# A change to a kernel

A Trainium2 kernel in Tile for eight cores. Each change is traced through the code before it is run; then its result is given, and at the end why.

## The inputs

From the reference program:

~~~python
D_MODEL = 1024
BATCH = 1
SEQ = 1024
DEPTH = 2
GRID_W = 64
CTX_LEN = 256
D_MIX = D_MODEL
D_RET = D_MIX // 2
D_RWKV = D_MIX - D_RET
HEAD_DIM = 64
N_RET_HEADS = D_RET // HEAD_DIM
N_RWKV_HEADS = D_RWKV // HEAD_DIM
RET_CHUNK = 128
LORA_W = 64
LORA_A = 64
SHIFT_K = 3
D_SHIFT = 3 * D_RWKV + LORA_W + LORA_A
D_IN = 4 * D_RET + D_SHIFT + D_RWKV
ROPE_BASE = 10000.0
NORM_EPS = 1e-6
RWKV_GN_EPS = 64e-5
IN_SPLITS = [D_RET, 2 * D_RET, 3 * D_RET, 4 * D_RET, 4 * D_RET + D_SHIFT]
RWKV_SPLITS = [D_RWKV, 2 * D_RWKV, 3 * D_RWKV, 3 * D_RWKV + LORA_W]
kernel_name = 'hymba_retention_rwkv7_prefix_dit'
~~~

The reference program's inputs, by name, type and shape, before any split over the cores:

~~~text
x: bfloat16 [1, 1024, 1024]
c: bfloat16 [1, 1024]
ctx: bfloat16 [1, 256, 1024]
c_ctx: bfloat16 [1024]
norm_w: bfloat16 [2, 1024]
w_mod: bfloat16 [2, 1024, 3072]
b_mod: bfloat16 [2, 3072]
w_in: bfloat16 [2, 1024, 4224]
ret_log_gamma: bfloat16 [2, 2, 8]
ret_norm_w: bfloat16 [2, 512]
rwkv_shift_w: bfloat16 [2, 3, 1664]
rwkv_w0: bfloat16 [2, 2, 512]
rwkv_w2: bfloat16 [2, 2, 64, 512]
rwkv_a0: bfloat16 [2, 2, 512]
rwkv_a2: bfloat16 [2, 2, 64, 512]
rwkv_k_k: bfloat16 [2, 512]
rwkv_k_a: bfloat16 [2, 512]
rwkv_r_k: bfloat16 [2, 8, 64]
rwkv_ln_w: bfloat16 [2, 512]
rwkv_ln_b: bfloat16 [2, 512]
w_out: bfloat16 [2, 1024, 1024]
final_norm_w: bfloat16 [1024]
~~~

## The kernel

This version passes the check below. Parts that the changes do not touch are left out, as marked.

~~~python
import math
import ml_dtypes
import numpy as np
import concourse.bass as bass
from concourse import mybir
from concourse.kernels.custom_comms.mesh import (
    tile_mesh_allgather_device,
    tile_mesh_alltoall_device,
)
BF = mybir.dt.bfloat16
F32 = mybir.dt.float32
ACT = mybir.ActivationFunctionType
OP = mybir.AluOpType
ALL = ("core_a", "core_b", "hbm")
GROUPS = [list(range(8))]
L = 2
NCH = 20
DECAY = -0.5 * math.exp(-0.5)
def input_shard_spec():
    return {
        "x": (None, ALL, None),
        "ctx": (None, ALL, None),
# ... lines 23 to 46 left out
    rot = np.zeros((128, 128))
# ... lines 48 to 57 left out
    def two(f, b=None):
        return np.concatenate([f, f if b is None else b], 0).astype(np.float64)
# ... lines 60 to 100 left out
    rope = np.stack([np.cos(ang), np.sin(ang)], 1).astype(ml_dtypes.bfloat16)
    return cst, off, fc, foff, rope
def kernel(tc, ins, outs):
# ... lines 104 to 113 left out
    ) as pa, tc.psum_pool(name="pb", bufs=2) as pb, tc.psum_pool(name="pz", bufs=2) as pz:
        def A(dt=F32):
            return pa.tile([128, 512 if dt == F32 else 1024], dt, name="A", tag="A")
        def B(dt=F32):
            return pb.tile([128, 512 if dt == F32 else 1024], dt, name="B", tag="B")
        def Zt():
            return pz.tile([128, 512], F32, name="Z", tag="Z")
        mm = nc.tensor.matmul
        V, S, G = nc.vector, nc.scalar, nc.gpsimd
        load = {"a": 0.0, "v": 0.0}
        box = {}
        def cost(e, n):
            load[e] += 60 + 1.04 * n if e == "v" else 80 + 0.83 * n
        def evac(o, i, n=512, e=None):
            if e is None:
                e = "a" if load["a"] <= load["v"] else "v"
            cost(e, n)
            if e == "a":
                return S.copy(o, i)
            return V.tensor_copy(o, i)
        def sync_after(a, b):
            tc.add_manual_dep(a.ins, b.ins.name, mybir.DependencyInfo(mybir.DependencyClass.Sync, mybir.DependencyReason.DATA), reason="order")
        def after(a, b):
            tc.add_manual_dep(a.ins, b.ins.name, mybir.DependencyInfo(mybir.DependencyClass.NoSync, mybir.DependencyReason.DATA), reason="order")
        cst = cp.tile([128, cst_np.shape[1]], BF, name="cst")
        r0t = cp.tile([30, 128], BF, name="r0t")
        rows = cp.tile([36, 128], BF, name="rows")
        crow = cp.tile([16, 128], BF, name="crow")
        wm = cp.tile([128, L, 8, 384], BF, name="wm", tag="wo")
        xs = cp.tile([128, 1024], BF, name="xs", tag="xs")
        cs_ = cp.tile([32, 1024], BF, name="cs_", tag="cs_")
        SD, GD, AD = nc.sync.dma_start, nc.gpsimd.dma_start, nc.scalar.dma_start
# ... lines 146 to 155 left out
        wi, wo = [None] * L, [None] * L
        blocks = {3: None, 2: (2048, 2560), 1: (1536, 3712), 4: (1024, 3072), 0: (0, 512)}
        def load_wi(l, js, dep=None):
            if wi[l] is None:
                wi[l] = cp.tile([128, 8, 640], BF, name=f"wi{l}", tag="wi")
            src = ins["w_in"][l, :, :].rearrange("(k p) n -> p k n", p=128)
            for j in js:
                if j == 3:
                    SD(out=wi[l][:, :, 384:512], in_=src[:, :, 3584:3712])
                    continue
                for h, base in enumerate(blocks[j]):
                    b = 128 * j + 64 * h
                    x = SD(out=wi[l][:, :, b : b + 64], in_=src[:, :, bass.ds(pid * 64 + base, 64)])
                    if dep is not None:
                        sync_after(x, dep)
        def load_wo(l, dep=None):
            wo[l] = cp.tile([128, 8, 1024], BF, name=f"wo{l}", tag="wo")
            for h in range(2):
                x = SD(out=wo[l][64 * h : 64 * h + 64],
                   in_=ins["w_out"][l, 512 * h : 512 * h + 512, :].rearrange("(r p) n -> p r n", p=64))
                if dep is not None:
                    sync_after(x, dep)
        V.memset(rows[:], 0.0)
        sw = ins["rwkv_shift_w"]
        def both(v, src):
            GD(out=rows[2 * v : 2 * v + 2, :].rearrange("p (d f) -> p d f", d=2),
               in_=src.unsqueeze(1).to_broadcast([2, 2, 64]))
        w2 = cp.tile([65, L, 128], BF, name="w2")
        xb = cp.tile([128, L, 128], BF, name="xb")
        lgb = cp.tile([128, 4], BF, name="lgb")
# ... lines 186 to 204 left out
        def C(k, p0=0, p1=128):
            return cst[p0:p1, CO[k][0] : CO[k][1]]
        ident = C("id")
        def const(v, name):
            t = cp.tile([128, 1], F32, name=name)
            V.memset(t[:], v)
            return t
# ... lines 212 to 215 left out
        one1 = cp.tile([128, 128], BF, name="one1")
        V.memset(one1[:], 1.0 / 1024)
        cth = cp.tile([16, 128], F32, name="cth")
        csl = cp.tile([16, 128], BF, name="csl")
        S.activation(cth[:], crow[:], ACT.Tanh, scale=0.5)
        ch_ = cp.tile([16, 128], F32, name="ch_")
# ... lines 222 to 225 left out
        cT = cp.tile([128, 16], BF, name="cT")
# ... lines 227 to 229 left out
        vec0 = cp.tile([128, 30], F32, name="vec0")
        V.tensor_copy(vec0[:], pst2[:, 0:30])
        md, scl, shb = [None] * L, [None] * L, [None] * L
        def adaln(l):
            mds = cp.tile([128, 3, 2], F32, name=f"mds{l}")
# ... lines 235 to 241 left out
            m = cp.tile([128, 8, 6], F32, name=f"md{l}")
# ... lines 243 to 246 left out
            scl[l] = cp.tile([128, 8, 2], F32, name=f"scl{l}")
# ... lines 248 to 250 left out
            shb[l] = cp.tile([128, 8, 2], BF, name=f"shb{l}")
            V.tensor_copy(shb[l][:], md[l][:, 0:8, :])
        adaln(0)
        xT = cp.tile([128, 8, 160], F32, name="xT")
        hsC = cp.tile([128, 8, 32], BF, name="hsC")
        hsA = cp.tile([128, 8, 64], BF, name="hsA")
        hsB = cp.tile([128, 8, 64], BF, name="hsB")
        hC = cp.tile([128, 8, 8, 32], BF, name="hC")
        hA = cp.tile([128, 8, 8, 64], BF, name="hA")
        hB = cp.tile([128, 8, 8, 64], BF, name="hB")
        rsx = cp.tile([128, 160], F32, name="rsx")
        b3 = cp.tile([128, 2], F32, name="b3")
        hx = cp.tile([128, 160], BF, name="hx")
        W = 1283
        xP = wp.tile([128, W], BF, name="xP")
        def new_u():
            box["u"] = wp.tile([128, 8, 160], F32, name="u", tag="KR")
            box["sqx"] = wp.tile([128, 8, 160], BF, name="sqx", tag="qk")
# ... lines 269 to 278 left out
        def lnexp():
            return S.preload_act_table_set("natural_log_exp_and_others")
        def warm(n, rhs):
            p = Zt()
            for _ in range(n):
                mm(p[:], lhsT=one1[:], rhs=rhs, start=True, stop=True)
        def norm_x(t0):
            p = B()
            for k in range(8):
                mm(p[:, t0:160], lhsT=one1[:], rhs=box["sqx"][:, k, t0:160], start=(k == 0), stop=(k == 7))
            S.activation(rsx[:, t0:160], p[:, t0:160], ACT.Ln, bias=eps6[:])
            S.activation(rsx[:, t0:160], rsx[:, t0:160], ACT.Exp, scale=-0.5)
        def gathers(*triples):
            with tc.collective(replica_groups=GROUPS, shared_outs=[o for o, _, _ in triples], sems=len(triples)) as cc:
                incs = [cc.remote_dma_broadcast_einops(o, i, remote_sem=sem, repeat=pat)
                        for (o, i, pat), sem in zip(triples, cc.sems)]
                for (o, _, _), inc, sem in zip(triples, incs, cc.sems):
                    cc.wait_inc(sem, inc, acquire=[o])
        def scale_u(l, j):
            S.mul(box["u"][:, j, 32:160], xT[:, j, 32:160], scl[l][:, j, 0:1])
            G.tensor_scalar(box["u"][:, j, 0:32], xT[:, j, 0:32], scl[l][:, j, 1:2], None, OP.mult)
        def norm_h(l):
            norm_x(0)
            if l == 0:
                x = V.tensor_tensor(box["u"][:], xT[:], rsx[:].unsqueeze(1).to_broadcast([128, 8, 160]), OP.mult)
                after(x, box["mds"])
            def mul(dst, a, b):
                if l == 0:
                    d = 1 if a == 0 else 0
                    return V.tensor_tensor(dst[:], box["u"][:, :, a:b], scl[l][:, :, d : d + 1].to_broadcast([128, 8, b - a]), OP.mult)
                return V.tensor_tensor(dst[:], box["u"][:, :, a:b], rsx[:, a:b].unsqueeze(1).to_broadcast([128, 8, b - a]), OP.mult)
# ... lines 310 to 335 left out
        fc = cp.tile([128, fc_np.shape[1]], BF, name="fc")
        late.append(SD(out=fc[:], in_=d_fc[:]))
        rope = cp.tile([128, 2, 1024], BF, name="rope")
        late.append(SD(out=rope[:], in_=d_rope[:]))
        late.append(SD(out=wm[:, 1], in_=ins["w_mod"][1, :, :].rearrange("(k p) n -> p k n", p=128)))
        def FC(k, p0=0, p1=128):
            return fc[p0:p1, FO[k][0] : FO[k][1]]
        dummy = cp.tile([128, 1], BF, name="dummy")
        gate_op = G.tensor_copy(dummy[:], hsB[:, 7, 63:64])
        rkP = wp.tile([128, W], BF, name="rkP")
        vP = wp.tile([128, W], BF, name="vP")
        addT = wp.tile([128, 1280], BF, name="addT")
        gate = wp.tile([128, 1280], BF, name="gate")
        txw = wp.tile([65, 1280], BF, name="txw")
        XTE = wp.tile([128, NCH, 80], BF, name="XTE")
        X2F = wp.tile([128, NCH, 80], BF, name="X2F")
        O1 = wp.tile([128, NCH, 64], BF, name="O1")
        O2 = wp.tile([128, NCH, 64], BF, name="O2")
        Y1 = wp.tile([128, NCH, 64], BF, name="Y1")
        ZN = wp.tile([128, NCH, 64], BF, name="ZN")
        mixT = wp.tile([128, 8, 160], BF, name="mixT")
        got = wp.tile([128, 8, 160], BF, name="got")
# ... lines 358 to 362 left out
        vec = cp.tile([128, 36], F32, name="vec")
        with tc.issue_after(last_h.ins):
            V.tensor_copy(vec[:], pst[:, 0:36])
        lg = cp.tile([128, 4], F32, name="lg")
        lgd = cp.tile([128, 2], F32, name="lgd")
        T = []
        def tables(l):
            t = {}
            def mk(name, shape, dt=BF):
                t[name] = cp.tile(shape, dt, name=f"{name}_{l}")
                return t[name]
            def v(i):
                return vec[:, 2 * i + l : 2 * i + l + 1]
            def vs(b, i):
                return vec[:, b + 3 * l + i : b + 3 * l + i + 1]
            drk, dx, dv = mk("drk", [128, 3, 128]), mk("dx", [128, 3, 128]), mk("dv", [128, 3, 128])
            hv = mk("hv", [128, 4], F32)
            X = V if l == 0 else G
# ... lines 381 to 394 left out
        with tc.issue_after(gate_op.ins), tc.issue_after(last_h.ins):
            G.memset(txw[64:65, :], 1.0)
            tables(0)
            G.tensor_copy(XTE[:, :, 64:80], C("e16").unsqueeze(1).to_broadcast([128, NCH, 16]))
            for t in (O1, O2, Y1):
                G.memset(t[:], 0.0)
            G.memset(addT[0:64, :], 0.0)
# ... lines 402 to 406 left out
        def ret_tables(l):
            t = T[l]
            def mk(name, shape, dt=BF):
                t[name] = cp.tile(shape, dt, name=f"{name}_{l}")
                return t[name]
            lf, lb = lg[:, 2 * l : 2 * l + 1], lg[:, 2 * l + 1 : 2 * l + 2]
            dm, d2 = mk("dm", [128, 128]), cp.tile([128, 2, 128], F32, name="d2", tag="d2")
            r = [S.activation(d2[:, 0], FC("relf"), ACT.Exp, scale=lf), S.activation(d2[:, 1], FC("relb"), ACT.Exp, scale=lb)]
            G.tensor_tensor(d2[:, 0], d2[:, 0], FC("mf"), OP.mult)
            G.tensor_tensor(d2[:, 1], d2[:, 1], FC("mb"), OP.mult)
            G.tensor_tensor(dm[:], d2[:, 0], d2[:, 1], OP.add)
            qd = mk("qd", [64, 2, 128])
            r.append(S.activation(qd[:, 0], FC("qf", 0, 64), ACT.Exp, scale=lf[0:64]))
            r.append(S.activation(qd[:, 1], FC("qb", 0, 64), ACT.Exp, scale=lb[0:64]))
            kd = mk("kd", [128, 2], F32)
            r.append(S.activation(kd[:, 0:1], FC("kf"), ACT.Exp, scale=lf))
            r.append(S.activation(kd[:, 1:2], FC("kb"), ACT.Exp, scale=lb))
            G.tensor_scalar(kd[:], kd[:], 0.125, None, OP.mult)
            cd = mk("cd", [128, 1], F32)
            r.append(S.activation(cd[:], FC("c"), ACT.Exp, scale=lgd[:, l : l + 1]))
            return r
        free = [f"s{i}" for i in range(16)]
        held = {}
        def flat(name):
            tag = free.pop(0)
            o = wp.tile([128, 1280], BF, name=name, tag=tag)
            held[name] = tag
            return o
        def mat(name):
            tag = free.pop(0)
            held[name] = tag
            return wp.tile([128, NCH, 64], BF, name=name, tag=tag)
        def drop(*names):
            for n in names:
                free.append(held.pop(n))
        SEGS = [(0, 256), (256, 512), (768, 512)]
        CG = [(0, 4), (4, 8), (12, 8)]
        def bc(k, n, w=64):
            return C(k).unsqueeze(1).to_broadcast([128, n, w])
        def chv(x):
            return x[:].rearrange("p (c t) -> p c t", t=64)
        def layer(l):
            t = T[l]
            last = l == L - 1
            def vv(i):
                return vec[:, 2 * i + l : 2 * i + l + 1]
            bia = wp.tile([128, 5, 2], F32, name="bia")
            def bias(j):
                p = B()
                for k in range(8):
                    mm(p[:, 0:2], lhsT=wi[l][:, k, j * 128 : j * 128 + 128], rhs=shb[l][:, k, :], start=(k == 0), stop=(k == 7))
                V.tensor_copy(bia[:, j], p[:, 0:2])
            def steps(j, fin, which=(0, 1, 2)):
                for i in which:
                    h, n = ((hC, 256), (hA, 512), (hB, 512))[i]
                    p = B()
                    for k in range(8):
                        mm(p[:, 0:n], lhsT=wi[l][:, k, j * 128 : j * 128 + 128], rhs=h[:, :, k, :],
                           start=(k == 0), stop=(k == 7))
                        if k == 7:
                            fin(i, p[:, 0:n].rearrange("p (r f) -> p r f", r=8), n,
                                bia[:, j, (1 if i == 0 else 0) : (2 if i == 0 else 1)])
                        yield
            def gemm(j, fin, which=(0, 1, 2)):
                for _ in steps(j, fin, which):
                    pass
            queue = []
            def fill(n):
                for _ in range(n):
                    while queue:
                        try:
                            next(queue[0])
                            break
                        except StopIteration:
                            queue.pop(0)
            def view(tile, i, c0, l0):
                if i == 0:
                    return tile[:, c0 : c0 + 256].rearrange("p (r f) -> p r f", r=8)
                return tile[:, l0 : l0 + 1024].rearrange("p (r f) -> p r f", r=8)[:, :, 64 * (i - 1) : 64 * i]
            def to_buf(dst, c0, l0, engs):
                def fin(i, p, n, b):
                    cost(engs[i], n)
                    if engs[i] == "v":
                        box["ev"] = V.tensor_scalar(view(dst, i, c0, l0), p, b, None, OP.add)
                    else:
                        box["ev"] = S.activation(view(dst, i, c0, l0), p, ACT.Identity, bias=b)
                return fin
            def convs(seg, *args):
                tok0, n = seg
                b = tok0 + (1 if tok0 < 256 else 2)
                for tap in range(3):
                    for ps, p0, lhs, c0, src, r0, rev in args:
                        w = src[r0 : r0 + 64, b + tap - 1 : b + tap - 1 + n].rearrange("p (c t) -> p c t", t=64)
                        if rev:
                            w = w[:, :, ::-1]
                        mm(ps[p0 : p0 + 64, 0:n], lhsT=lhs[r0 : r0 + 64, tap, c0 : c0 + 64], rhs=w,
                           start=(tap == 0), stop=(tap == 2))
            def prod(Lf, Rf, fin, n=64, add=None, f=()):
                groups = CG if n <= 64 else [(5 * i, 5) for i in range(4)] if n <= 100 else [(4 * i, 4) for i in range(5)]
                for gi, (c0, per) in enumerate(groups):
                    p = A()
                    if add is not None:
                        mm(p[:, 0 : per * n], lhsT=ident, rhs=add(c0, per), start=True, stop=False)
                    for i in range(per):
                        for d in range(2):
                            q = slice(64 * d, 64 * d + 64)
                            o = p[q, i * n : i * n + n]
                            rr = Rf(c0 + i, d, q)
                            if len(rr.shape) == 3:
                                o = o.rearrange("p (a b) -> p a b", a=rr.shape[1])
                            mm(o, lhsT=Lf(c0 + i, d, q), rhs=rr, start=add is None, stop=add is None or i == per - 1)
                    fin(c0, per, p[:, 0 : per * n].rearrange("p (c t) -> p c t", t=n))
                    fill(f[gi] if gi < len(f) else 0)
            def M(x):
                return lambda c, d, q: x[q, c]
            def into(o, e=None):
                return lambda c0, n, p: evac(o[:, c0 : c0 + n], p, 64 * n, e)
            def P(o, Lm, Rm, e=None):
                prod(M(Lm), M(Rm), into(o, e))
                return o
            def mask(o, k, sl=None):
                def fin(c0, n, p):
                    cost("v", 64 * n)
                    V.tensor_tensor(o[:, c0 : c0 + n], p, bc(k, n), OP.mult)
                return fin
            tanhs = []
            e1x = wp.tile([128, NCH, 65], BF, name="e1x", tag="e1x")
            V.memset(e1x[:, :, 0:1], 1.0)
            tha = flat("tha")
            for sg in SEGS:
                a, n = sg
                p, pa2 = A(), A()
                convs(sg, (p, 0, t["dx"], 0, xP, 0, False), (pa2, 0, t["dx"], 0, xP, 64, False),
                      (pa2, 64, t["dx"], 64, xP, 64, True))
                tanhs.append(S.activation(txw[0:64, a : a + n], p[0:64, 0:n], ACT.Tanh))
                tanhs.append(S.activation(tha[:, a : a + n], pa2[:, 0:n], ACT.Tanh, scale=0.5, bias=t["hv"][:, 2:3]))
            lw = flat("lw")[:].rearrange("p (a b) -> p a b", b=128)
            for a, n in SEGS:
                p = A()
                for i in range(n // 128):
                    mm(p[:, i * 128 : i * 128 + 128], lhsT=txw[:, a + i * 128 : a + i * 128 + 128], rhs=w2[:, l], start=True, stop=True)
                thz = wp.tile([128, 512], F32, name="thz", tag="f", bufs=3)
                tanhs.append(S.activation(thz[:, 0:n], p[:, 0:n], ACT.Tanh, scale=0.5))
                V.tensor_scalar(lw[:, a // 128 : (a + n) // 128].rearrange("p a b -> p (a b)"), thz[:, 0:n], 1.0, None, OP.add)
            bias(2)
            gemm(2, to_buf(rkP, 1, 258, "vvv"), (0,))
            if l == 0:
                load_wi(0, [1, 4, 0], dep=box["ev"])
            gemm(2, to_buf(rkP, 1, 258, "vvv"), (1, 2))
            if l == 0:
                for x in late:
                    sync_after(x, box["ev"])
            else:
                load_wo(l, dep=box["ev"])
            ei = flat("ei")
            pc_ = wp.tile([128, NCH], F32, name="pcd")
            for a, n in SEGS:
                p = A()
                for i in range(n // 128):
                    c = a // 128 + i
                    mm(p[0:64, i * 128 : i * 128 + 128], lhsT=lw[:, c, 0:64], rhs=C("tif"), start=True, stop=True)
                    mm(p[64:128, i * 128 : i * 128 + 128], lhsT=lw[:, c, 64:128], rhs=C("tib"), start=True, stop=True)
                pv = p[:, 0:n].rearrange("p (c t) -> p c t", t=64)
                cs = slice(a // 64, (a + n) // 64)
                tanhs.append(S.activation(e1x[:, cs, 1:65], pv, ACT.Exp, scale=DECAY))
                tanhs.append(S.activation(ei[:, a : a + n], p[:, 0:n], ACT.Exp, scale=-DECAY))
                tanhs.append(S.activation(pc_[:, cs], pv[:, :, 63], ACT.Exp, scale=DECAY))
            drop("lw")
            k2, r2 = flat("k2"), flat("r2")
            sq = flat("sq")
            for sg in SEGS:
                a, n = sg
                pk, pr = A(), A()
                convs(sg, (pk, 0, t["drk"], 0, rkP, 64, False), (pr, 64, t["drk"], 64, rkP, 0, True),
                      (pk, 64, t["drk"], 64, rkP, 64, True), (pr, 0, t["drk"], 0, rkP, 0, False))
                V.tensor_copy(k2[:, a : a + n], pk[:, 0:n])
                S.activation(sq[:, a : a + n], pk[:, 0:n], ACT.Square, scale=vv(1))
                evac(r2[:, a : a + n], pr[:, 0:n], n, "v" if a == 256 else "a")
            pl_ = lnexp()
            for x in tanhs:
                after(pl_, x)
            with tc.issue_after(pl_.ins):
                rn = flat("rn")
                for a, n in SEGS:
                    p = A()
                    mm(p[:, 0:n], lhsT=C("ob"), rhs=sq[:, a : a + n], start=True, stop=True)
                    lnt = wp.tile([128, 512], F32, name="lnt", tag="f", bufs=3)
                    S.activation(lnt[:, 0:n], p[:, 0:n], ACT.Ln, scale=float(2.0**20))
                    S.activation(rn[:, a : a + n], lnt[:, 0:n], ACT.Exp, scale=-0.5, bias=b10[:])
            bias(4)
            gemm(4, to_buf(vP, 1, 258, "aaa"))
            bias(0)
            bias(1)
            qk = wp.tile([128, 1280], BF, name="qk", tag="qk")
            gh = wp.tile([128, 1280], BF, name="gh")
            def fin_gate(i, p, n, b):
                c0, w = (0, 256) if i == 0 else (256 + 512 * (i - 1), 512)
                box["gl"] = S.activation(view(gh, i, 0, 256), p, ACT.Identity, bias=b)
            def silu(lo, hi):
                n = hi - lo
                gm = wp.tile([128, 512], BF, name="gm", tag="gm", bufs=2)
                e = wp.tile([128, 512], F32, name="ge", tag="f", bufs=3)
                G.tensor_scalar(gm[:, 0:n], gh[:, lo:hi], -80.0, None, OP.max)
                S.activation(e[:, 0:n], gm[:, 0:n], ACT.Exp, scale=-1.0)
                S.activation(e[:, 0:n], e[:, 0:n], ACT.Ln, bias=1.0)
                S.activation(gm[:, 0:n], e[:, 0:n], ACT.Exp, scale=-1.0)
                G.tensor_tensor(gate[:, lo:hi], gh[:, lo:hi], gm[:, 0:n], OP.mult)
            gemm(0, to_buf(qk, 0, 256, "aaa"), (0,))
            if not last:
                gemm(1, fin_gate, (0,))
            queue.append(steps(0, to_buf(qk, 0, 256, "aaa"), (1, 2)))
            queue.append(steps(1, fin_gate, (1, 2)))
            fill(4)
            vPr = wp.tile([64, W], BF, name="vPr", tag="vPr")
            G.tensor_copy(vPr[:], vP[64:128, ::-1])
            aa, kap = tha, rn
            V.tensor_scalar(aa[:], tha[:], 0.5, 0.5, OP.mult, OP.add)
            kt = mat("kt")
            km = kt[:].rearrange("p c t -> p (c t)")
            V.tensor_scalar(km, aa[:], vv(2), t["hv"][:, 3:4], OP.mult, OP.add)
            V.tensor_tensor(km, km, k2[:], OP.mult)
            KR = wp.tile([128, NCH, 2, 64], BF, name="KR", tag="KR")
# ... lines 629 to 631 left out
            for (a, n), (c0, nc_) in zip(SEGS, CG):
                s_ = slice(a, a + n)
                c_ = slice(c0, c0 + nc_)
                V.tensor_scalar(rn[:, s_], rn[:, s_], 1e12, vv(1), OP.min, OP.mult)
                V.tensor_tensor(kap[:, s_], rn[:, s_], k2[:, s_], OP.mult)
# ... lines 637 to 642 left out
            G.tensor_tensor(dg[:], bc("i2", NCH), pc_[:].unsqueeze(2).to_broadcast([128, NCH, 64]), OP.mult)
            rk = flat("rk")
            G.tensor_tensor(rk[0:64], r2[0:64], k2[0:64], OP.mult)
            drop("rn", "sq", "tha", "ei", "r2", "k2")
            if l == 0:
                with tc.issue_after(pl_.ins):
                    ret_tables(0)
                    ret_tables(1)
            def kr0(c, d, q):
                return KR[q, c, 0]
            def kr(c, d, q):
                return KR[q, c].rearrange("p a b -> p (a b)")
            load["a"] = load["v"] = 0.0
            XN, Ar = mat("XN"), mat("Ar")
            BT, HT = mat("BT"), mat("HT")
            XT = XTE[:, :, 0:64]
            BG = wp.tile([128, NCH, 2, 64], BF, name="BG")
            BH, GT = BG[:, :, 0, :], BG[:, :, 1, :]
            def fin_two(o1, m1, o2, m2):
                def fin(c0, n, p):
                    cost("v", 64 * n)
                    V.tensor_tensor(o1[:, c0 : c0 + n], p[:, :, 0:64], bc(m1, n), OP.mult)
                    evac(o2[:, c0 : c0 + n], p[:, :, 64:128], 64 * n, "a")
                    G.tensor_tensor(o2[:, c0 : c0 + n], o2[:, c0 : c0 + n], bc(m2, n), OP.mult)
                return fin
            def fin_a(c0, n, p):
                cost("v", 64 * n)
                V.tensor_tensor(XN[:, c0 : c0 + n], p, bc("mxn", n), OP.mult)
                evac(Ar[:, c0 : c0 + n], p, 64 * n, "a")
            def small(o):
                return lambda c0, n, p: evac(o[:, c0 : c0 + n], p, 16 * n)
            prod(kr0, M(bt), fin_a)
            prod(M(bt), kr, fin_two(XT, "mxt", GT, "mi"), n=128)
            S1 = wp.tile([128, NCH, 16], BF, name="S1")
            S2 = wp.tile([128, NCH, 16], BF, name="S2")
            S3 = wp.tile([128, NCH, 16], BF, name="S3")
            X2T, F1 = X2F[:, :, 0:64], X2F[:, :, 64:80]
            def fin_x2(c0, n, p):
                cost("v", 16 * n)
                evac(X2T[:, c0 : c0 + n], p[:, :, 0:64], 64 * n)
                V.tensor_tensor(F1[:, c0 : c0 + n], p[:, :, 64:80], bc("e16", n, 16), OP.add)
            X2N = P(mat("X2N"), XT, XN)
            prod(M(XN), M(XTE), fin_x2, n=80)
            drop("XN")
            G.tensor_tensor(O1[:].rearrange("p c (b w j) -> p c b w j", b=2, w=2)[:, :, :, 0, :],
                            Ar[:].rearrange("p c (b w j) -> p c b w j", b=2, w=2)[:, :, :, 0, :],
                            C("mo1").rearrange("p (b j) -> p b j", b=2).unsqueeze(1).to_broadcast([128, NCH, 2, 16]), OP.mult)
            G.tensor_tensor(O2[:, :, 0:32], Ar[:, :, 0:32], bc("mo2", NCH, 32), OP.mult)
            drop("Ar")
            V2 = mat("V2")
            KB = wp.tile([128, NCH, 128], BF, name="KB")
            def toks(src, dst):
                for c0, n in CG:
                    p = A()
                    for i in range(n):
                        for d in range(2):
                            q = slice(64 * d, 64 * d + 64)
                            mm(p[q, i * 64 : i * 64 + 64], lhsT=src(c0 + i, d, q), rhs=ident[q, q], start=True, stop=True)
                    evac(dst[:, c0 : c0 + n], p[:, 0 : 64 * n].rearrange("p (a b) -> p a b", b=64), 64 * n)
            X4N = P(mat("X4N"), X2T, X2N)
            prod(M(kt), kr, fin_two(BT, "ms", HT, "mi"), n=128)
            prod(M(X2N), M(F1), small(S1), n=16, add=lambda c0, n: F1[:, c0 : c0 + n], f=(1, 1, 1))
            drop("X2N")
            prod(M(X4N), M(S1), small(S2), n=16, add=lambda c0, n: S1[:, c0 : c0 + n], f=(1, 1, 1))
            prod(M(X4N), M(S2), small(S3), n=16, f=(1, 1, 1))
            T16T = mat("T16T")
            def fin_t16(c0, n, p):
                cost("v", 64 * n)
                V.tensor_tensor(T16T[:, c0 : c0 + n].rearrange("p c (b j) -> p c b j", b=4),
                                p.unsqueeze(2).to_broadcast([128, n, 4, 16]),
                                C("m16").rearrange("p (b j) -> p b j", b=4).unsqueeze(1).to_broadcast([128, n, 4, 16]), OP.mult)
            prod(M(X4N), M(S3), fin_t16, n=16, add=lambda c0, n: S2[:, c0 : c0 + n], f=(1, 1, 1))
            drop("X4N")
            T16N = mat("T16N")
            toks(M(T16T), T16N)
            for c0, n in CG:
                p = A()
                for i in range(n):
                    b = (c0 + i) * 64 + (1 if c0 < 4 else 2)
                    for tap in range(3):
                        mm(p[0:64, i * 64 : i * 64 + 64], lhsT=vP[64:128, b + tap - 1 : b + tap + 63],
                           rhs=t["dv"][64:128, tap, 0:64], start=(tap == 0), stop=(tap == 2))
                        s0 = W - 1 - (b + 62 + tap)
                        mm(p[64:128, i * 64 : i * 64 + 64], lhsT=vPr[0:64, s0 : s0 + 64],
                           rhs=t["dv"][0:64, tap, 0:64], start=(tap == 0), stop=(tap == 2))
                evac(V2[:, c0 : c0 + n].rearrange("p a b -> p (a b)"), p[:, 0 : 64 * n], 64 * n)
            toks(kr0, KB[:, :, 0:64])
            def odd(x):
                return lambda c, d, q: x[q, c].rearrange("p (b w j) -> p b w j", b=2, w=2)[:, :, 1, :]
            def odds(o):
                def fin(c0, n, p):
                    evac(o[:, c0 : c0 + n].rearrange("p c (b w j) -> p c b w j", b=2, w=2)[:, :, :, 1, :],
                         p.rearrange("p c (b j) -> p c b j", b=2), 32 * n)
                return fin
            prod(M(O1), odd(T16T), odds(Y1), n=32, f=(0, 1, 1))
            prod(M(BT), M(V2), lambda c0, n, p: evac(KB[:, c0 : c0 + n, 64:128], p, 64 * n))
            prod(M(T16N), odd(Y1), odds(T16T), n=32,
                 add=lambda c0, n: T16T[:, c0 : c0 + n].rearrange("p c (b w j) -> p c b w j", b=2, w=2)[:, :, :, 1, :], f=(0, 1, 1))
            prod(M(Y1), lambda c, d, q: T16N[q, c, 0:16], lambda c0, n, p: evac(T16N[:, c0 : c0 + n, 0:16], p, 16 * n),
                 n=16, add=lambda c0, n: T16N[:, c0 : c0 + n, 0:16], f=(1, 1, 1))
            Y2 = wp.tile([128, NCH, 32], BF, name="Y2")
            prod(M(O2), lambda c, d, q: T16T[q, c, 32:64], lambda c0, n, p: evac(Y2[:, c0 : c0 + n], p, 32 * n), n=32, f=(1, 1, 1))
            prod(M(T16N), M(Y2), lambda c0, n, p: evac(T16T[:, c0 : c0 + n, 32:64], p, 32 * n), n=32,
                 add=lambda c0, n: T16T[:, c0 : c0 + n, 32:64])
            fill(100)
            if l == 0:
                load_wi(1, [3, 2, 1, 4, 0])
            if not last:
                silu(0, 256)
            silu(256, 768)
            silu(768, 1280)
            KH = mat("KH")
            prod(M(bt), M(dg), into(BH))
            prod(M(kt), M(dg), into(KH))
            WU = wp.tile([128, NCH, 128], BF, name="WU")
            flip = [0]
            def fin_wu(c0, n, p):
                flip[0] ^= 1
                cost("v" if flip[0] else "a", 512)
                if flip[0]:
                    V.tensor_scalar(WU[:, c0 : c0 + n], p, -1.0, None, OP.mult)
                else:
                    S.mul(WU[:, c0 : c0 + n], p, -1.0)
            prod(M(T16T), M(KB), fin_wu, n=128)
            def wk(c, d, q):
                return WU[q, c, 0:64]
            t1 = flat("t1")[:, 0:1024]
            t2 = flat("t2")[:, 0:1024]
            G.tensor_tensor(t1, qk[:, 256:1280], rope[:, 0], OP.mult)
            for h in range(2):
                p = A()
                hs = slice(512 * h, 512 * h + 512)
                mm(p[:], lhsT=C("rot"), rhs=qk[:, 256 + 512 * h : 768 + 512 * h], start=True, stop=True)
                V.tensor_tensor(t2[:, hs], p[:], rope[:, 1, hs], OP.mult)
            qr = flat("qr")[0:64]
            kr_ = flat("kr")[0:64]
            G.tensor_copy(qr[:, 0:256], qk[0:64, 0:256])
            G.tensor_copy(kr_[:, 0:256], qk[64:128, 0:256])
            V.tensor_tensor(kr_[:, 256:1280], t1[64:128], t2[64:128], OP.add)
            V.tensor_tensor(qr[:, 256:1280], t1[0:64], t2[0:64], OP.add)
            drop("t1", "t2")
            kdt = flat("kdt")[:].rearrange("p (d a b) -> p d a b", d=2, a=10)
            vt = wp.tile([128, 10, 64], BF, name="vt")
            p = A(BF)
            for c in range(10):
                nc.tensor.transpose(p[:, c * 64 : c * 64 + 64], kr_[:, c * 128 : c * 128 + 128], ident[0:64, 0:64])
            for d in range(2):
                V.tensor_scalar(kdt[:, d].rearrange("p a b -> p (a b)"), p[:, 0:640], t["kd"][:, d : d + 1], None, OP.mult)
            p = A(BF)
            for c in range(10):
                b0 = c * 128 + (1 if c < 2 else 2)
                nc.tensor.transpose(p[:, c * 64 : c * 64 + 64], vP[0:64, b0 : b0 + 128], ident[0:64, 0:64])
            V.tensor_copy(vt[:].rearrange("p a b -> p (a b)"), p[:, 0:640])
            MT, QT = mat("MT"), mat("QT")
            for c0, per in [(4 * i, 4) for i in range(5)]:
                p = A()
                pv = p[:].rearrange("p (c a t) -> p c a t", a=2, t=64)
                cs = slice(c0, c0 + per)
                mm(pv[:, :, 0, :], lhsT=ident, rhs=dg[:, cs], start=True, stop=False)
                mm(pv[:, :, 1, :], lhsT=ident, rhs=KR[:, cs, 1, :], start=False, stop=False)
                for i in range(per):
                    for d in range(2):
                        q = slice(64 * d, 64 * d + 64)
                        mm(p[q, i * 128 : i * 128 + 128], lhsT=wk(c0 + i, d, q),
                           rhs=BG[q, c0 + i].rearrange("p a b -> p (a b)"), start=False, stop=(i == per - 1))
                evac(MT[:, cs], pv[:, :, 0, :], 256, "a")
                evac(QT[:, cs], pv[:, :, 1, :], 256, "v")
            drop("BT", "T16T", "T16N", "kt", "bt", "dg")
            order = [list(range(NCH)), [3, 2, 1, 0] + list(range(19, 3, -1))]
            Zh = wp.tile([128, NCH, 64], BF, name="Zh", tag="vPr")
            V.memset(Zh[:, 0], 0.0)
            for s in range(NCH - 1):
                o = Zt()
                for d in range(2):
                    c = order[d][s]
                    q = slice(64 * d, 64 * d + 64)
                    mm(o[q, 0:64], lhsT=KH[q, c], rhs=V2[q, c], start=True, stop=False)
                for d in range(2):
                    c = order[d][s]
                    q = slice(64 * d, 64 * d + 64)
                    mm(o[q, 0:64], lhsT=BH[q, c], rhs=WU[q, c, 64:128], start=False, stop=False)
                for d in range(2):
                    c = order[d][s]
                    q = slice(64 * d, 64 * d + 64)
                    mm(o[q, 0:64], lhsT=MT[q, c], rhs=Zh[q, s], start=False, stop=True)
                S.copy(Zh[:, s + 1], o[:, 0:64])
                for X, s0, s1 in ((V, 0, 4), (V, 4, 16), (V, 16, 20)):
                    if s + 1 == s1 - 1:
                        c0 = 0 if s0 == 0 else 24 - s1
                        X.tensor_copy(ZN[0:64, s0:s1], Zh[0:64, s0:s1])
                        X.tensor_copy(ZN[64:128, c0 : c0 + s1 - s0], Zh[64:128, s0:s1][:, ::-1])
            drop("MT", "KH")
            if l == 0:
                adaln(1)
                load_wo(0)
            rord = [list(range(10)), [1, 0] + list(range(9, 1, -1))]
            Ss = wp.tile([128, 10, 64], F32, name="Ss", tag="e1x")
            V.memset(Ss[:, 0], 0.0)
            for s0, ns in ((0, 8), (8, 1)):
                pu = A()
                for s in range(ns):
                    for d in range(2):
                        c = rord[d][s0 + s]
                        mm(pu[64 * d : 64 * d + 64, s * 64 : s * 64 + 64], lhsT=kdt[:, d, c], rhs=vt[:, c], start=True, stop=True)
                for s in range(ns):
                    V.scalar_tensor_tensor(Ss[:, s0 + s + 1], Ss[:, s0 + s], t["cd"][:], pu[:, s * 64 : s * 64 + 64], OP.mult, OP.add)
            Sn = wp.tile([128, 10, 64], BF, name="Sn")
            G.tensor_copy(Sn[0:64], Ss[0:64])
            G.tensor_copy(Sn[64:128, 0:2], Ss[64:128, 0:2][:, ::-1])
            G.tensor_copy(Sn[64:128, 2:10], Ss[64:128, 2:10][:, ::-1])
            sc = flat("sc")[:].rearrange("p (a b) -> p a b", b=128)
            for a, n in SEGS:
                p = A()
                cs = slice(a // 128, (a + n) // 128)
                for i in range(n // 128):
                    c = a // 128 + i
                    mm(p[:, i * 128 : i * 128 + 128], lhsT=kr_[:, c * 128 : c * 128 + 128], rhs=qr[:, c * 128 : c * 128 + 128],
                       start=True, stop=True)
                V.tensor_tensor(sc[:, cs], p[:, 0:n].rearrange("p (c t) -> p c t", t=128),
# ... lines 862 to 879 left out
            def groups(x, sl):
                return x[:].rearrange("p (g f) -> p g f", f=256)[:, sl]
            for pc3 in ([0], [2, 3], [1, 4]):
# ... lines 883 to 900 left out
                ysq = wp.tile([128, 512], BF, name="ysq", tag="ysq", bufs=2)
# ... lines 902 to 905 left out
                rs = wp.tile([128, 512], F32, name="rs", tag="f", bufs=3)
                S.activation(rs[:, 0:n], pn[:, 0:n], ACT.Ln, bias=epsm[:])
                S.activation(rs[:, 0:n], rs[:, 0:n], ACT.Exp, scale=-0.5)
                yb = wp.tile([128, 512], BF, name="yb", tag="yb", bufs=2)
# ... lines 910 to 925 left out
            if last:
                fin = cp.tile([128, 8, 128], BF, name="fin", tag="xs")
# ... lines 928 to 948 left out
        rst = cp.tile([128, 1], F32, name="rst")
        S.activation(rst[:], p[:, 0:1], ACT.Ln, bias=eps6[:])
        S.activation(rst[:], rst[:], ACT.Exp, scale=-0.5)
        ot = cp.tile([128, 1024], BF, name="ot", tag="cs_")
        S.mul(ot[:, 0:512], box["pf"][0][:, 0:512], rst[:])
        V.tensor_scalar(ot[:, 512:1024], box["pf"][1][:, 0:512], rst[:], None, OP.mult)
        every = cp.tile([128, 8, 1024], BF, name="every", tag="wo")
# ... lines 956 to 958 left out
~~~

## The check

Each version is built for the chip and then run in the instruction-level simulator with its race detector on. The run must end, and the outputs must be finite and agree with the reference within bounds. A version can fail by a data race, a semaphore race, a deadlock, NaN or inf, wrong values, a read of memory that it has not written, or a refusal by the build. The simulator fills memory that was never written with NaN and refuses most reads of bytes that still belong to an earlier tile. Tile gives a tile its slot at its first write; tiles of one tag take their slots in the order in which the code first writes them, while other ready work may be reordered; a deadlock over slots is found when the kernel is built.

## Change 1, to the kernel above

~~~diff
--- before.py
+++ after.py
@@ -461,8 +461,10 @@
                     h, n = ((hC, 256), (hA, 512), (hB, 512))[i]
                     p = B()
                     for k in range(8):
-                        mm(p[:, 0:n], lhsT=wi[l][:, k, j * 128 : j * 128 + 128], rhs=h[:, :, k, :],
-                           start=(k == 0), stop=(k == 7))
+                        x = mm(p[:, 0:n], lhsT=wi[l][:, k, j * 128 : j * 128 + 128], rhs=h[:, :, k, :],
+                               start=(k == 0), stop=(k == 7))
+                        if box.get("pin") is not None:
+                            after(x, box["pin"])
                         if k == 7:
                             fin(i, p[:, 0:n].rearrange("p (r f) -> p r f", r=8), n,
                                 bia[:, j, (1 if i == 0 else 0) : (2 if i == 0 else 1)])
@@ -471,7 +473,8 @@
                 for _ in steps(j, fin, which):
                     pass
             queue = []
-            def fill(n):
+            def fill(n, pin=None):
+                box["pin"] = pin
                 for _ in range(n):
                     while queue:
                         try:
@@ -479,6 +482,7 @@
                             break
                         except StopIteration:
                             queue.pop(0)
+                box["pin"] = None
             def view(tile, i, c0, l0):
                 if i == 0:
                     return tile[:, c0 : c0 + 256].rearrange("p (r f) -> p r f", r=8)
@@ -514,9 +518,9 @@
                             rr = Rf(c0 + i, d, q)
                             if len(rr.shape) == 3:
                                 o = o.rearrange("p (a b) -> p a b", a=rr.shape[1])
-                            mm(o, lhsT=Lf(c0 + i, d, q), rhs=rr, start=add is None, stop=add is None or i == per - 1)
+                            x = mm(o, lhsT=Lf(c0 + i, d, q), rhs=rr, start=add is None, stop=add is None or i == per - 1)
                     fin(c0, per, p[:, 0 : per * n].rearrange("p (c t) -> p c t", t=n))
-                    fill(f[gi] if gi < len(f) else 0)
+                    fill(f[gi] if gi < len(f) else 0, x)
             def M(x):
                 return lambda c, d, q: x[q, c]
             def into(o, e=None):
@@ -593,8 +597,6 @@
                     lnt = wp.tile([128, 512], F32, name="lnt", tag="f", bufs=3)
                     S.activation(lnt[:, 0:n], p[:, 0:n], ACT.Ln, scale=float(2.0**20))
                     S.activation(rn[:, a : a + n], lnt[:, 0:n], ACT.Exp, scale=-0.5, bias=b10[:])
-            bias(4)
-            gemm(4, to_buf(vP, 1, 258, "aaa"))
             bias(0)
             bias(1)
             qk = wp.tile([128, 1280], BF, name="qk", tag="qk")
@@ -607,18 +609,18 @@
                 gm = wp.tile([128, 512], BF, name="gm", tag="gm", bufs=2)
                 e = wp.tile([128, 512], F32, name="ge", tag="f", bufs=3)
                 G.tensor_scalar(gm[:, 0:n], gh[:, lo:hi], -80.0, None, OP.max)
+                cost("a", 3 * n + 200)
                 S.activation(e[:, 0:n], gm[:, 0:n], ACT.Exp, scale=-1.0)
                 S.activation(e[:, 0:n], e[:, 0:n], ACT.Ln, bias=1.0)
                 S.activation(gm[:, 0:n], e[:, 0:n], ACT.Exp, scale=-1.0)
                 G.tensor_tensor(gate[:, lo:hi], gh[:, lo:hi], gm[:, 0:n], OP.mult)
+            gemm(1, fin_gate, (1, 2) if last else (0, 1, 2))
+            bias(4)
+            gemm(4, to_buf(vP, 1, 258, "aaa"), (0,))
             gemm(0, to_buf(qk, 0, 256, "aaa"), (0,))
-            if not last:
-                gemm(1, fin_gate, (0,))
+            queue.append(steps(4, to_buf(vP, 1, 258, "aaa"), (1, 2)))
             queue.append(steps(0, to_buf(qk, 0, 256, "aaa"), (1, 2)))
-            queue.append(steps(1, fin_gate, (1, 2)))
             fill(4)
-            vPr = wp.tile([64, W], BF, name="vPr", tag="vPr")
-            G.tensor_copy(vPr[:], vP[64:128, ::-1])
             aa, kap = tha, rn
             V.tensor_scalar(aa[:], tha[:], 0.5, 0.5, OP.mult, OP.add)
             kt = mat("kt")
@@ -673,6 +675,10 @@
                 return lambda c0, n, p: evac(o[:, c0 : c0 + n], p, 16 * n)
             prod(kr0, M(bt), fin_a)
             prod(M(bt), kr, fin_two(XT, "mxt", GT, "mi"), n=128)
+            if not last:
+                silu(0, 256)
+            silu(256, 768)
+            silu(768, 1280)
             S1 = wp.tile([128, NCH, 16], BF, name="S1")
             S2 = wp.tile([128, NCH, 16], BF, name="S2")
             S3 = wp.tile([128, NCH, 16], BF, name="S3")
@@ -701,20 +707,23 @@
                     evac(dst[:, c0 : c0 + n], p[:, 0 : 64 * n].rearrange("p (a b) -> p a b", b=64), 64 * n)
             X4N = P(mat("X4N"), X2T, X2N)
             prod(M(kt), kr, fin_two(BT, "ms", HT, "mi"), n=128)
-            prod(M(X2N), M(F1), small(S1), n=16, add=lambda c0, n: F1[:, c0 : c0 + n], f=(1, 1, 1))
+            prod(M(X2N), M(F1), small(S1), n=16, add=lambda c0, n: F1[:, c0 : c0 + n], f=(1, 1, 2))
             drop("X2N")
-            prod(M(X4N), M(S1), small(S2), n=16, add=lambda c0, n: S1[:, c0 : c0 + n], f=(1, 1, 1))
-            prod(M(X4N), M(S2), small(S3), n=16, f=(1, 1, 1))
+            prod(M(X4N), M(S1), small(S2), n=16, add=lambda c0, n: S1[:, c0 : c0 + n], f=(1, 1, 2))
+            prod(M(X4N), M(S2), small(S3), n=16, f=(0, 1, 1))
             T16T = mat("T16T")
             def fin_t16(c0, n, p):
                 cost("v", 64 * n)
                 V.tensor_tensor(T16T[:, c0 : c0 + n].rearrange("p c (b j) -> p c b j", b=4),
                                 p.unsqueeze(2).to_broadcast([128, n, 4, 16]),
                                 C("m16").rearrange("p (b j) -> p b j", b=4).unsqueeze(1).to_broadcast([128, n, 4, 16]), OP.mult)
-            prod(M(X4N), M(S3), fin_t16, n=16, add=lambda c0, n: S2[:, c0 : c0 + n], f=(1, 1, 1))
+            prod(M(X4N), M(S3), fin_t16, n=16, add=lambda c0, n: S2[:, c0 : c0 + n], f=(0, 1, 1))
             drop("X4N")
             T16N = mat("T16N")
             toks(M(T16T), T16N)
+            box["pin"] = None
+            vPr = wp.tile([64, W], BF, name="vPr", tag="vPr")
+            G.tensor_copy(vPr[:], vP[64:128, ::-1])
             for c0, n in CG:
                 p = A()
                 for i in range(n):
@@ -734,12 +743,12 @@
                     evac(o[:, c0 : c0 + n].rearrange("p c (b w j) -> p c b w j", b=2, w=2)[:, :, :, 1, :],
                          p.rearrange("p c (b j) -> p c b j", b=2), 32 * n)
                 return fin
-            prod(M(O1), odd(T16T), odds(Y1), n=32, f=(0, 1, 1))
+            prod(M(O1), odd(T16T), odds(Y1), n=32, f=(1, 2, 2))
             prod(M(BT), M(V2), lambda c0, n, p: evac(KB[:, c0 : c0 + n, 64:128], p, 64 * n))
             prod(M(T16N), odd(Y1), odds(T16T), n=32,
-                 add=lambda c0, n: T16T[:, c0 : c0 + n].rearrange("p c (b w j) -> p c b w j", b=2, w=2)[:, :, :, 1, :], f=(0, 1, 1))
+                 add=lambda c0, n: T16T[:, c0 : c0 + n].rearrange("p c (b w j) -> p c b w j", b=2, w=2)[:, :, :, 1, :], f=(1, 2, 2))
             prod(M(Y1), lambda c, d, q: T16N[q, c, 0:16], lambda c0, n, p: evac(T16N[:, c0 : c0 + n, 0:16], p, 16 * n),
-                 n=16, add=lambda c0, n: T16N[:, c0 : c0 + n, 0:16], f=(1, 1, 1))
+                 n=16, add=lambda c0, n: T16N[:, c0 : c0 + n, 0:16], f=(1, 2, 2))
             Y2 = wp.tile([128, NCH, 32], BF, name="Y2")
             prod(M(O2), lambda c, d, q: T16T[q, c, 32:64], lambda c0, n, p: evac(Y2[:, c0 : c0 + n], p, 32 * n), n=32, f=(1, 1, 1))
             prod(M(T16N), M(Y2), lambda c0, n, p: evac(T16T[:, c0 : c0 + n, 32:64], p, 32 * n), n=32,
@@ -747,10 +756,34 @@
             fill(100)
             if l == 0:
                 load_wi(1, [3, 2, 1, 4, 0])
-            if not last:
-                silu(0, 256)
-            silu(256, 768)
-            silu(768, 1280)
+            t1 = flat("t1")[:, 0:1024]
+            t2 = flat("t2")[:, 0:1024]
+            G.tensor_tensor(t1, qk[:, 256:1280], rope[:, 0], OP.mult)
+            for h in range(2):
+                p = A()
+                hs = slice(512 * h, 512 * h + 512)
+                mm(p[:], lhsT=C("rot"), rhs=qk[:, 256 + 512 * h : 768 + 512 * h], start=True, stop=True)
+                evac(t2[:, hs], p[:], 512, "a")
+                G.tensor_tensor(t2[:, hs], t2[:, hs], rope[:, 1, hs], OP.mult)
+            qr = flat("qr")[0:64]
+            kr_ = flat("kr")[0:64]
+            G.tensor_copy(qr[:, 0:256], qk[0:64, 0:256])
+            G.tensor_copy(kr_[:, 0:256], qk[64:128, 0:256])
+            G.tensor_tensor(kr_[:, 256:1280], t1[64:128], t2[64:128], OP.add)
+            G.tensor_tensor(qr[:, 256:1280], t1[0:64], t2[0:64], OP.add)
+            drop("t1", "t2")
+            kdt = flat("kdt")[:].rearrange("p (d a b) -> p d a b", d=2, a=10)
+            vt = wp.tile([128, 10, 64], BF, name="vt")
+            p = A(BF)
+            for c in range(10):
+                nc.tensor.transpose(p[:, c * 64 : c * 64 + 64], kr_[:, c * 128 : c * 128 + 128], ident[0:64, 0:64])
+            for d in range(2):
+                S.mul(kdt[:, d].rearrange("p a b -> p (a b)"), p[:, 0:640], t["kd"][:, d : d + 1])
+            p = A(BF)
+            for c in range(10):
+                b0 = c * 128 + (1 if c < 2 else 2)
+                nc.tensor.transpose(p[:, c * 64 : c * 64 + 64], vP[0:64, b0 : b0 + 128], ident[0:64, 0:64])
+            evac(vt[:].rearrange("p a b -> p (a b)"), p[:, 0:640], 640, "a")
             KH = mat("KH")
             prod(M(bt), M(dg), into(BH))
             prod(M(kt), M(dg), into(KH))
@@ -766,33 +799,6 @@
             prod(M(T16T), M(KB), fin_wu, n=128)
             def wk(c, d, q):
                 return WU[q, c, 0:64]
-            t1 = flat("t1")[:, 0:1024]
-            t2 = flat("t2")[:, 0:1024]
-            G.tensor_tensor(t1, qk[:, 256:1280], rope[:, 0], OP.mult)
-            for h in range(2):
-                p = A()
-                hs = slice(512 * h, 512 * h + 512)
-                mm(p[:], lhsT=C("rot"), rhs=qk[:, 256 + 512 * h : 768 + 512 * h], start=True, stop=True)
-                V.tensor_tensor(t2[:, hs], p[:], rope[:, 1, hs], OP.mult)
-            qr = flat("qr")[0:64]
-            kr_ = flat("kr")[0:64]
-            G.tensor_copy(qr[:, 0:256], qk[0:64, 0:256])
-            G.tensor_copy(kr_[:, 0:256], qk[64:128, 0:256])
-            V.tensor_tensor(kr_[:, 256:1280], t1[64:128], t2[64:128], OP.add)
-            V.tensor_tensor(qr[:, 256:1280], t1[0:64], t2[0:64], OP.add)
-            drop("t1", "t2")
-            kdt = flat("kdt")[:].rearrange("p (d a b) -> p d a b", d=2, a=10)
-            vt = wp.tile([128, 10, 64], BF, name="vt")
-            p = A(BF)
-            for c in range(10):
-                nc.tensor.transpose(p[:, c * 64 : c * 64 + 64], kr_[:, c * 128 : c * 128 + 128], ident[0:64, 0:64])
-            for d in range(2):
-                V.tensor_scalar(kdt[:, d].rearrange("p a b -> p (a b)"), p[:, 0:640], t["kd"][:, d : d + 1], None, OP.mult)
-            p = A(BF)
-            for c in range(10):
-                b0 = c * 128 + (1 if c < 2 else 2)
-                nc.tensor.transpose(p[:, c * 64 : c * 64 + 64], vP[0:64, b0 : b0 + 128], ident[0:64, 0:64])
-            V.tensor_copy(vt[:].rearrange("p a b -> p (a b)"), p[:, 0:640])
             MT, QT = mat("MT"), mat("QT")
             for c0, per in [(4 * i, 4) for i in range(5)]:
                 p = A()
~~~

### Trace

1. The diff, hunk by hunk.
 - `steps`: each matmul is kept as `x` and, if `box["pin"]` is set, gets `after(x, box["pin"])`.
 - `fill(n, pin=None)` sets `box["pin"]` on entry and clears it on exit.
 - `prod` keeps its last matmul and passes it to `fill`.
 - `bias(4)` and `gemm(4, ...)` into `vP` leave their old place. `gemm(1, fin_gate, ...)` now runs whole, then `bias(4)`, block 4 segment 0 and block 0 segment 0. The queue becomes block 4 (1, 2), then block 0 (1, 2).
 - `silu` gains a `cost` line, and its calls move up, behind the second `prod`.
 - Fill counts `f` change in seven `prod` calls.
 - `vPr` and its copy move behind `toks(M(T16T), T16N)`.
 - The rope, `qr`, `kr_`, `kdt`, `vt` block moves ahead of `KH`, with several operations moved from `V` to `G` or `S`. Slot tags s0..s15 and PSUM tag A are touched.

2. Pin direction. Could `after` point the wrong way and close a cycle? `after(a, b)` records `a.ins` with `b.ins.name`, and `after(pl_, x)` uses it to put the table preload behind the tanhs, so the first argument runs later. In `prod`, `x` is the last matmul of a group already traced; the filler matmuls are traced after it. Every new edge runs backwards in program order and between two TensorE instructions, so it needs no semaphore. No reverse edge is printed: the pinned matmul does not read anything the filler makes in that call. `prod` always has `per` of at least 4, so `x` is bound. With the queue empty, `fill` only sets and clears the key.

3. Does `vPr` read `vP` before the queued steps have written it? This is the sharp point, because Tile's dependencies follow the order of the code. `yield` stands inside the `k` loop, so one `next` is one matmul: `steps(4, ..., (1, 2))` yields 16 times, and `fin` runs on nexts 8 and 16, each before its yield.
 - `fill(4)` gives 4 (i = 1, k = 0..3).
 - The `prod` calls with no `f` pass 0 each. `prod(kr0, M(bt), ...)`, the two `n=128` ones, X2N, `fin_x2` and X4N are of this kind.
 - S1 has three groups in `CG` and (1, 1, 2): total 8, so segment 1 is evacuated here.
 - S2 (1, 1, 2): total 12. S3 (0, 1, 1): total 14.
 - `fin_t16` (0, 1, 1): total 16. The sixteenth next runs i = 2, k = 7 and its `fin`.
 `toks` calls no fill. Then `G.tensor_copy(vPr[:], vP[64:128, ::-1])` follows. The count is exact with no margin, and all three segments are written.

4. Columns of `vP`. `view` writes 1..256 for segment 0 and, from l0 = 258, columns 258..1281 for the others. The pads 0, 257 and 1282 are set in lines left out and not touched by the diff. The direct reads `vP[64:128, ...]` in the V2 loop and the `vt` transposes also come after step 3's sixteenth next. Closed by the order of the code.

5. Does block 0 finish before `qk` is read? 16 nexts remain. The `odds` prods give (1, 2, 2) = 5, 5, and T16N's 5, making 15; Y2's (1, 1, 1) reaches the rest, and `fill(100)` follows anyway. When the block 4 generator ends, `StopIteration` pops it and the inner `while` goes on to block 0. `G.tensor_tensor(t1, qk[:, 256:1280], ...)` stands after `fill(100)`. Columns 0:256 come from `gemm(0, ..., (0,))`.

6. Biases and weights. `bias(0)` and `bias(1)` precede `gemm(1)`; `bias(4)` precedes block 4. `load_wi(0, [1, 4, 0], ...)` stands far above, so all three blocks have their DMAs traced. `load_wi(1, ...)` stays behind `fill(100)`, after the last reader of `wi[0]`.

7. PSUM slots of `B`. A filler holds one `B` tile while `prod` uses `A`. Could another `B` user starve it? Between `fill(4)` and `fill(100)` no printed line takes `B` but the steps, one tile open at a time, each released by its `fin`; `bias` calls are all earlier. Different tiles have different banks, so interleaved groups do not clear one another's bits; the Trainium skill puts that clearing at one 2 KiB bank by quadrant.

8. `silu` earlier. Its reads of `gh` need `gemm(1, ...)`, which is now complete before the queue is formed. In the last layer segment 0 of `gh` is not written, and `silu(0, 256)` is skipped there. The `f` tag's first writes go `thz`, `lnt`, `ge`, later `rs`, with 3 buffers; each has its readers traced close behind it. `gm` rotates over 2 with readers in the same call. No holder waits on a later tile. `Exp` and `Ln` may be scheduled nearer the tanhs, but a table load is placed ahead of any activation that needs one, so only time could suffer.

9. `vPr` and `Zh` share a tag. First writes run vPr, Zh, vPr, Zh over the two layers. vPr's last reader is the V2 loop, ahead of `V.memset(Zh[:, 0], 0.0)`; Zh of layer 0 has its readers before layer 1 reaches the copy. No inversion.

10. Slots of `flat` and `mat`. In layer 0, after `T16N`, taking `bt` and `dg` as the two names allotted in lines left out, free is s2, s4, s3, s11, s12, s15, s6. Then t1 = s2, t2 = s4, qr = s3, kr = s11; dropping appends s2, s4; kdt = s12, KH = s15, MT = s6, QT = s2. Seven free against four live in the first peak, and the earlier order already held one more (KH) at that peak. Earlier owners (ei, r2, k2, XN, Ar, X2N, X4N) have their last printed reads above. QT takes t1's slot, whose readers are the two adds already traced. The same names are held afterwards as before, so the list balances into layer 1.

11. Legality of moved operations. `G.tensor_tensor(t2[:, hs], t2[:, hs], ...)` touches SBUF only, after `evac(..., "a")` has emptied PSUM, so GpSimd's lack of PSUM access is respected. `kr_` reads t1 and t2 at partitions 64..127 and writes 0..63; both inputs start together, and GpSimd already moves data that way in `G.tensor_copy(kr_[:, 0:256], qk[64:128, 0:256])`. Ordering between its cores, which the Trainium skill warns is not given by consecutive Pool instructions, is met by the waits Tile draws for these read-after-write pairs. `S.mul(kdt..., p, t["kd"][:, d : d + 1])` takes a float32 per-partition scale, the form of `scale_u`; ScalarE may read bf16 PSUM and writes SBUF. `kd` is made in `ret_tables`, traced before.

12. Values. t2 gains one store to bf16 before the sine product; it was stored as bf16 already, so any added error is at most of the size the path has. `evac` may choose other engines after the `cost` line, and both compute the same copy. `KH`, `BH` and `WU` read none of what moved.

13. Weighing. The riskiest new access is the reversed `vP` read into `vPr`; it closes on 4 + 4 + 4 + 2 + 2 = 16, with `fin` before the sixteenth yield. No fault is found on any schedule; what remains is builder behaviour in unseen lines. The forecast is a pass.

Verdict before the run: it passes the check (chance of passing: 88 in 100).

### Result

The version passed the check.

## Why change 1 passed

A near version read memory that it had not written, or went out of bounds:

~~~text
concourse.bass_interp.WorkerFailure: Worker process crashed during simulation: 1 (exit code 1), 2 (exit code 1), 3 (exit code 1), 4 (exit code 1), 5 (exit code 1), 6 (exit code 1), 7 (exit code 1), 8 (exit code 1)
Worker 1 raised RuntimeError: Attempt to read data for sbuf tensor vP_351 (id: 47) accessed memory that's partially uninitialized
(The other workers' errors are in this exception's `raised`, and on stderr.)
~~~

From that version to this one:

~~~diff
--- before.py
+++ after.py
@@ -622,6 +622,4 @@
             queue.append(steps(0, to_buf(qk, 0, 256, "aaa"), (1, 2)))
             fill(4)
-            vPr = wp.tile([64, W], BF, name="vPr", tag="vPr")
-            G.tensor_copy(vPr[:], vP[64:128, ::-1])
             aa, kap = tha, rn
             V.tensor_scalar(aa[:], tha[:], 0.5, 0.5, OP.mult, OP.add)
~~~

The change leaves block 4's segments 1 and 2 in the queue, so the riskiest access is the read of all of `vP` by `G.tensor_copy(vPr[:], vP[64:128, ::-1])`. It holds because that copy now stands behind `toks(M(T16T), T16N)`. `steps(4, ..., (1, 2))` yields 16 times and `fin` runs before the yield at k = 7. The counts are 4 from `fill(4)`, 4 and 4 from (1, 1, 2) twice, 2 and 2 from (0, 1, 1) twice, which make exactly 16. Tile derives dependencies from the order of the code, so the copy waits for these writers.

The near version still had the copy directly after `fill(4)`. There only matmuls k = 0..3 of segment 1 had been traced, and no `fin` for segments 1 and 2. Columns 258 to 1281 therefore had no writer in front of the read. Its message says that `vP_351` was read "partially uninitialized". It names no reader, but only those two lines differ and of them only the copy reads `vP`, so the early copy is the reader. In the kernel before the change, the whole `gemm(4, to_buf(vP, 1, 258, "aaa"))` stood in front of the copy. The rule comes from the code and the message.

The trace in hindsight. The forecast was right. Step 3 decided it: 4, 8, 12, 14, 16, recounted, with `fin` before the sixteenth yield. Step 11's "met by the waits Tile draws" was a guess. Counted from start partition 64, the `kr_` add has core 0 reading partitions 64 to 79 of `t2`, which core 4 wrote in the full-width product. Whether Tile puts a wait between those two Pool instructions is not printed. Step 4's pads rested on left-out lines, and step 10's slots on `bt` and `dg` allotted in left-out lines; the pass settles both as far as the check goes. Not run: the copy behind 5 to 15 yields; the near version had it behind 4.

To carry over. When work that fills a buffer is moved into a queue drained piecemeal, count the drains traced before each reader, and check that the last write is issued before the final yield counted.
